# A change to a kernel

A Trainium2 kernel in raw Bass. Each change is traced through the code before it is run; then its result is given, and at the end why.

## The inputs

From the reference program:

~~~python
D_MODEL = 1024
BATCH = 1
SEQ = 1024
DEPTH = 2
GRID_W = 64
CTX_LEN = 256
EPS = 1e-6
NEG_INF = -1e30
HEAD_DIM = 64
N_Q_HEADS = (D_MODEL // 2) // HEAD_DIM
N_KV_HEADS = N_Q_HEADS // 4
Q_GROUP = N_Q_HEADS // N_KV_HEADS
WINDOW = 128
BLOCK = 128
ROPE_BASE = 10000.0
ATT_WIDTH = N_Q_HEADS * HEAD_DIM
KV_WIDTH = N_KV_HEADS * HEAD_DIM
GM_WIDTH = D_MODEL // 2
GM_GROUPS = 8
GM_GROUP_DIM = GM_WIDTH // GM_GROUPS
CHUNK = 128
Q_END = ATT_WIDTH
KV_END = Q_END + 2 * KV_WIDTH
IN_WIDTH = KV_END + 2 * GM_WIDTH
MIX_WIDTH = ATT_WIDTH + GM_WIDTH
POOL_SIZES = (2, 4, 8, 16)
POOL_GROUPS = len(POOL_SIZES)
POOL_GROUP_DIM = D_MODEL // POOL_GROUPS
D_FF_DENSE = 256 * ((8 * D_MODEL // 3 + 255) // 256)
N_EXPERTS = 8
TOP_K = 2
D_FF_EXPERT = 7 * D_MODEL // 2
N_EVEN = (DEPTH + 1) // 2
N_ODD = DEPTH // 2
kernel_name = "hybrid_window_gmlp_pool_moe_dit"
_drawn_inputs = setup_inputs
def setup_inputs(seed: int = 0) -> dict:
    key = jax.random.key(seed)
    ks = jax.random.split(key, 24)
    D = D_MODEL
    f32 = jnp.float32
    nrm = lambda k, shp, s: jax.random.normal(k, shp, f32) * s
    return {
        "x": nrm(ks[0], (BATCH, SEQ, D), 1.0),
        "c": nrm(ks[1], (BATCH, D), 1.0),
        "ctx": nrm(ks[2], (BATCH, CTX_LEN, D), 1.0),
        "c_ctx": nrm(ks[3], (D,), 1.0),
        "w_ada": nrm(ks[4], (DEPTH, D, 6 * D), D ** -0.5),
        "b_ada": nrm(ks[5], (DEPTH, 6 * D), 0.02),
        "w_in": nrm(ks[6], (N_EVEN, D, IN_WIDTH), D ** -0.5),
        "attn_sink": nrm(ks[7], (N_EVEN, N_Q_HEADS), 1.0),
        "gm_gain": 1.0 + nrm(ks[8], (N_EVEN, GM_WIDTH), 0.1),
        "gm_w_s": nrm(ks[9], (N_EVEN, GM_GROUPS, CHUNK, CHUNK), CHUNK ** -0.5),
        "gm_b_s": 1.0 + nrm(ks[10], (N_EVEN, GM_GROUPS, CHUNK), 0.1),
        "w_out": nrm(ks[11], (N_EVEN, MIX_WIDTH, D), MIX_WIDTH ** -0.5),
        "ffn_w_gate": nrm(ks[12], (N_EVEN, D, D_FF_DENSE), D ** -0.5),
        "ffn_w_up": nrm(ks[13], (N_EVEN, D, D_FF_DENSE), D ** -0.5),
        "ffn_w_down": nrm(ks[14], (N_EVEN, D_FF_DENSE, D), D_FF_DENSE ** -0.5),
        "pool_w": nrm(ks[15], (N_ODD, POOL_GROUPS, POOL_GROUP_DIM, POOL_GROUP_DIM), POOL_GROUP_DIM ** -0.5),
        "pool_scale": 1.0 + nrm(ks[16], (N_ODD, D), 0.1),
        "router_w": nrm(ks[17], (N_ODD, D, N_EXPERTS), D ** -0.5),
        "moe_w_gate": nrm(ks[18], (N_ODD, N_EXPERTS, D, D_FF_EXPERT), D ** -0.5),
        "moe_w_up": nrm(ks[19], (N_ODD, N_EXPERTS, D, D_FF_EXPERT), D ** -0.5),
        "moe_w_down": nrm(ks[20], (N_ODD, N_EXPERTS, D_FF_EXPERT, D), D_FF_EXPERT ** -0.5),
        "final_gain": 1.0 + nrm(ks[21], (D,), 0.1),
    }
def setup_inputs(seed=0):
    import zlib
    import numpy as np
    out = dict(_drawn_inputs(seed))
    spreads = {}
    factors = {'attn_sink': 31.127}
    for name, (base, spread) in spreads.items():
        noise = np.random.default_rng([zlib.crc32(name.encode()), seed]).standard_normal(out[name].shape)
        drawn = base * np.exp(spread * noise) if base else spread * noise
        out[name] = __import__('jax').numpy.asarray(drawn.astype(out[name].dtype))
    for name, factor in factors.items():
        out[name] = (out[name] * factor).astype(out[name].dtype)
    return out
~~~

## The kernel

This version passes the check below. Parts that the changes do not touch are left out, as marked.

~~~python
from contextlib import ExitStack
import numpy as np
import concourse.bass as bass
from concourse import mybir
P = 128
D = 1024
SEQ = 1024
CTX_LEN = 256
DEPTH = 2
GRID_W = 64
EPS = 1e-6
NEG_INF = -1e30
HEAD = 64
Q_HEADS = D // 2 // HEAD
KV_WIDTH = Q_HEADS // 4 * HEAD
Q_END = Q_HEADS * HEAD
KV_END = Q_END + 2 * KV_WIDTH
GM_GROUPS = 8
WINDOW = 128
POOL_SIZES = (2, 4, 8, 16)
ROPE_BASE = 10000.0
FF_DENSE = 2816
FF_EXPERT = 3584
N_EXPERTS = 8
TOP_K = 2
REST_VECTORS = [(0, v) for v in range(2, 6)] + [(1, v) for v in range(6)]
KD = D // P
TX = SEQ // P
TC = CTX_LEN // P
CHUNK_FF = 256
FB = CHUNK_FF // P
TOKENS = 512
TILES_PASS = TOKENS // P
ROUND = 32
WIDTHS = (128, 160) + tuple(range(256, TOKENS + 1, ROUND))
MAX_PASSES = N_EXPERTS + (TOP_K * SEQ - N_EXPERTS) // TOKENS
MAX_PASSES_PAD = 16
SLOT_TILES = MAX_PASSES * TILES_PASS
LISTED_TILES = SLOT_TILES + TILES_PASS
def constants():
    f = np.float32
    out = {"ident": np.eye(P, dtype=f), "ones": np.ones((P, P), f)}
    axis = HEAD // 2
    inv = (f(ROPE_BASE) ** (-np.arange(0, axis, 2, dtype=f) / f(axis))).astype(f)
    t = np.arange(SEQ)
    angle = np.stack([(t // GRID_W).astype(f)[:, None] * inv, (t % GRID_W).astype(f)[:, None] * inv], 1)
    cos, sin = np.cos(angle).astype(f), np.sin(angle).astype(f)
    out["cos"] = np.stack([cos, cos], 2).reshape(SEQ, HEAD)
    out["sin"] = np.stack([-sin, sin], 2).reshape(SEQ, HEAD)
    q, k = np.arange(P)[:, None], np.arange(-P, 2 * P)[None, :]
    out["mask"] = np.where(abs(k - q) <= WINDOW, 0.0, NEG_INF).astype(f)
    full = np.zeros((len(POOL_SIZES), SEQ, SEQ), f)
    for g, w in enumerate(POOL_SIZES):
        for i in range(SEQ):
            lo, hi = max(i - w // 2, 0), min(i + (w - 1 - w // 2), SEQ - 1) + 1
            full[g, lo:hi, i] = f(1.0) / f(hi - lo)
            full[g, i, i] -= f(1.0)
    tile = [slice(i * P, (i + 1) * P) for i in range(TX)]
    out["band"] = np.stack([full[:, tile[i], tile[i]] for i in (0, 1, TX - 1)], 1)
    out["edge"] = np.stack([full[:, tile[0], tile[1]], full[:, tile[1], tile[0]]], 1)
    out["before"] = np.triu(np.ones((P, P), f), 1)
    out["count_up"] = np.arange(MAX_PASSES_PAD, dtype=f)
    out["width_starts"] = np.array((0,) + WIDTHS[:-1], f)
    out["half_starts"] = (np.arange(TOKENS // ROUND) * 2 * ROUND).astype(f)
# ... lines 65 to 71 left out
    def sem(name):
        used.append(nc.alloc_semaphore(f"{phase}_{name}"))
        return used[-1]
    ctx.callback(clear)
    return sem
def modulation_phase(nc, mod, dram, keep):
    F, R = mybir.dt.float32, mybir.dt.float32r
    ACT, ALU = mybir.ActivationFunctionType, mybir.AluOpType
    ctx = ExitStack()
    with ctx:
        def sb(n, s, d=F):
            return ctx.enter_context(nc.sbuf_tensor(f"mod_{n}", s, d))
# ... lines 84 to 88 left out
        sem = phase_semaphores(nc, ctx, "mod")
# ... lines 90 to 102 left out
        x_full = sb("x_full", [P, 2, TOKENS])
        wide_ps = [ps(f"wide{i}", [P, 512]) for i in range(2)]
        col_ps = [ps(f"col{i}", [P, 4, 2]) for i in range(2)]
        turn_ps = [ps(f"turn{i}", [P, TOKENS]) for i in range(3)]
        small_ld, x_ld = sem("small_ld"), [sem(f"x_ld{i}") for i in range(3)]
# ... lines 108 to 111 left out
        turned, whole, rounded, split = sem("turned"), sem("whole"), sem("rounded"), sem("split")
# ... lines 113 to 128 left out
        def _(pool):
            x_tiles = mod["x"].rearrange("a (t p) d -> p (a t) d", p=P)
            pool.dma_start(x_sb[:, 0:4, :], x_tiles[:, 0:4, :]).then_inc(x_ld[0], 16)
            pool.dma_start(x_sb[:, 4:TX, :], x_tiles[:, 4:TX, :]).then_inc(x_ld[1], 16)
            pool.dma_start(x_sb[:, TX:TX + TC, :], mod["ctx"].rearrange("a (t p) d -> p (a t) d", p=P)).then_inc(x_ld[2], 16)
# ... lines 134 to 173 left out
        def _(act):
            act.wait_ge(small_ld, 48)
            act.activation(c_silu[:, :, :], c_col[:, :, :], ACT.Silu).then_inc(silu, 1)
            for t in range(TX + TC):
                act.wait_ge(x_ld[min(t // 4, 2)], 16)
# ... lines 179 to 184 left out
            for t in range(TX + TC):
                act.activation(x_sb[:, t, :], x_sb[:, t, :], ACT.Copy, scale=rstd[:, t:t + 1]).then_inc(normed, 1)
            act.wait_ge(col_out, CHUNKS)
            i = 0
            for first, tiles, col in GROUPS:
                w = tiles * P
                for k in range(KD):
                    act.wait_ge(turned, i + 1)
                    if i >= 2:
                        act.wait_ge(split, i - 1)
# ... lines 195 to 198 left out
                    act.activation(keep["x_hi"][:, k, first * P:first * P + w], x_full[:, i % 2, 0:w], ACT.Copy)\
                       .then_inc(rounded, 1)
                    i += 1
        @block.vector
        def _(dve):
# ... lines 204 to 231 left out
            for first, tiles, _ in GROUPS:
                for k in range(KD):
                    dve.wait_ge(rounded, i + 1)
                    here = slice(first * P, (first + tiles) * P)
                    dve.tensor_tensor(keep["x_lo"][:, k, here], x_full[:, i % 2, 0:tiles * P],
                                      keep["x_hi"][:, k, here].bitcast(F), ALU.subtract).then_inc(split, 1)
                    i += 1
def projection_phase(nc, w_in, dram, keep):
    F, R = mybir.dt.float32, mybir.dt.float32r
    ACT, ALU = mybir.ActivationFunctionType, mybir.AluOpType
    ctx = ExitStack()
    with ctx:
        def sb(n, s, d=F):
            return ctx.enter_context(nc.sbuf_tensor(f"proj_{n}", s, d))
# ... lines 246 to 250 left out
        sem = phase_semaphores(nc, ctx, "proj")
        W = 256
        raw = [sb(f"raw{i}", [P, KD, W]) for i in range(2)]
        w_hi = [sb(f"w_hi{i}", [P, KD, W], R) for i in range(2)]
        w_lo = [sb(f"w_lo{i}", [P, KD, W], R) for i in range(2)]
# ... lines 256 to 264 left out
        rounded, split, mm, turned, turned_out, ready, chain, squared = (
            sem(n) for n in ("rounded", "split", "mm", "turned", "turned_out", "ready", "chain", "squared"))
# ... lines 267 to 275 left out
        def _(sp):
            rows = w_in.rearrange("a (k p) f -> p (a k) f", p=P)
            for i, piece in enumerate(PIECES):
                if i >= 2:
                    sp.wait_ge(split, i - 1)
                to, done = raw[i % 2], raw_ld[i % 2]
# ... lines 282 to 297 left out
        def _(pe):
# ... lines 299 to 308 left out
            for u, (i, t) in enumerate(UNITS):
                pe.wait_ge(split, i + 1)
# ... lines 311 to 324 left out
        def _(act):
            def round_piece(i):
# ... lines 327 to 329 left out
                act.activation(w_hi[i % 2][:, :, :], raw[i % 2][:, :, :], ACT.Copy).then_inc(rounded, 1)
            def copy_turned(u):
# ... lines 332 to 334 left out
                if piece[0] == "q":
                    to = keep["q_t"][:, 2 * int(piece[1]):2 * int(piece[1]) + 2, t * P:(t + 1) * P]
                    act.activation(to, turn_ps[i % 2][:, :, :], ACT.Copy, scale=float(HEAD) ** -0.5).then_inc(turned_out, 1)
                else:
                    act.activation(keep["k_t"][:, t * P:(t + 1) * P], turn_ps[i % 2][:, 0, :], ACT.Copy).then_inc(turned_out, 1)
# ... lines 340 to 359 left out
        def _(dve):
# ... lines 361 to 365 left out
            def rest(i):
                dve.wait_ge(rounded, i + 1)
                dve.tensor_tensor(w_lo[i % 2][:, :, :], raw[i % 2][:, :, :], w_hi[i % 2][:, :, :].bitcast(F), ALU.subtract)\
                   .then_inc(split, 1)
            def rotate(u, t, heads, to):
# ... lines 371 to 376 left out
                for s in range(2):
# ... lines 378 to 380 left out
                    last = dve.tensor_tensor(o, x, y.to_broadcast([P, heads, 2, HEAD // 4]), ALU.mult)
# ... lines 382 to 410 left out
def attention_phase(nc, sink, w_ada, dram, keep):
    F = mybir.dt.float32
    ACT, ALU, AX = mybir.ActivationFunctionType, mybir.AluOpType, mybir.AxisListType
    ctx = ExitStack()
    with ctx:
        def sb(n, s, d=F):
            return ctx.enter_context(nc.sbuf_tensor(f"att_{n}", s, d))
# ... lines 418 to 422 left out
        sem = phase_semaphores(nc, ctx, "att")
# ... lines 424 to 594 left out
        def _(act):
# ... lines 596 to 608 left out
            def divide(s):
# ... lines 610 to 614 left out
                act.activation(prob[b][:, 0:last - first], prob[b][:, 0:last - first], ACT.Copy, scale=inverse[b][:, :])\
                   .then_inc(scaled, 1)
                act.wait_ge(far_exp, s + 1)
                act.activation(prob[b][:, 3 * P:3 * P + CTX], prob[b][:, 3 * P:3 * P + CTX], ACT.Copy, scale=inverse[b][:, :])\
                   .then_inc(scaled, 1)
            def copy_turned(s):
# ... lines 621 to 626 left out
                act.activation(prob_t[g % 2][:, 0:(last - first) // P, h, :],
                               near_t[:, 0:last - first].rearrange("p (a q) -> p a q", q=P), ACT.Copy).then_inc(near_copied, 1)
                act.wait_ge(far_turned, s + 1)
                act.activation(prob_t[g % 2][:, 3:3 + TC, h, :], far_t[:, 0:CTX].rearrange("p (a q) -> p a q", q=P), ACT.Copy)\
# ... lines 631 to 639 left out
def modulation_rest_phase(nc, b_ada, w_out, dram, keep):
    F = mybir.dt.float32
    ACT, ALU = mybir.ActivationFunctionType, mybir.AluOpType
    ctx = ExitStack()
    with ctx:
        def sb(n, s):
            return ctx.enter_context(nc.sbuf_tensor(f"rest_{n}", s, F))
        sem = phase_semaphores(nc, ctx, "rest")
# ... lines 648 to 657 left out
        KB = 2
        BLOCKS = KD // KB
        raw = [sb(f"raw{i}", [P, KB, D]) for i in range(2)]
        raw_ld, rounded, split = [sem(f"raw_ld{i}") for i in range(2)], sem("rounded"), sem("split")
        block = ctx.enter_context(nc.Block())
        @block.sync
        def _(sp):
# ... lines 665 to 672 left out
            for b in range(BLOCKS):
                if b >= 2:
                    sp.wait_ge(split, b - 1)
                sp.dma_start(raw[b % 2][:, :, :], blocks[:, b * KB:(b + 1) * KB, :]).then_inc(raw_ld[b % 2], 16)
# ... lines 677 to 695 left out
        def _(act):
            for b in range(BLOCKS):
                act.wait_ge(raw_ld[b % 2], 16 * (b // 2 + 1))
                act.activation(keep["w_out_hi"][:, b * KB:(b + 1) * KB, :], raw[b % 2][:, :, :], ACT.Copy).then_inc(rounded, 1)
        @block.vector
        def _(dve):
# ... lines 702 to 709 left out
            for b in range(BLOCKS):
                dve.wait_ge(rounded, b + 1)
                dve.tensor_tensor(keep["w_out_lo"][:, b * KB:(b + 1) * KB, :], raw[b % 2][:, :, :],
                                  keep["w_out_hi"][:, b * KB:(b + 1) * KB, :].bitcast(F), ALU.subtract).then_inc(split, 1)
# ... lines 714 to 719 left out
def mixer_output_phase(nc, gm, dram, keep):
    F, R = mybir.dt.float32, mybir.dt.float32r
    ACT, ALU = mybir.ActivationFunctionType, mybir.AluOpType
    ctx = ExitStack()
    with ctx:
        def sb(n, s, d=F):
            return ctx.enter_context(nc.sbuf_tensor(f"mix_{n}", s, d))
# ... lines 727 to 731 left out
        sem = phase_semaphores(nc, ctx, "mix")
# ... lines 733 to 740 left out
        cat_hi = [sb(f"cat_hi{i}", [P, KD, P], R) for i in range(2)]
        cat_lo = [sb(f"cat_lo{i}", [P, KD, P], R) for i in range(2)]
# ... lines 743 to 751 left out
        ld, x_ld = sem("ld"), [sem(f"x_ld{i}") for i in range(2)]
# ... lines 753 to 765 left out
        def _(sp):
# ... lines 767 to 769 left out
            for t in range(TX):
                if t >= 2:
                    sp.wait_ge(x_ok, t - 1)
                sp.dma_start(x_in[t % 2][:, :], x_tiles[t]).then_inc(x_ld[t % 2], 16)
# ... lines 774 to 821 left out
        def _(act):
            for i in range(2):
                act.wait_ge(w_turned, i + 1)
                act.activation(w_s_t[:, 4 * i:4 * i + 4, :], turn_ps[i][:, :, :], ACT.Copy).then_inc(w_copied, 1)
            act.wait_ge(mean_ok, 1)
            act.activation(root[:, :], mean[:, :], ACT.Sqrt).then_inc(rooted, 1)
            def round_cat(t):
                for half in range(2):
# ... lines 830 to 833 left out
                    act.activation(cat_hi[t % 2][:, 4 * half:4 * half + 4, :], by_feature(t, half), ACT.Copy)\
                       .then_inc(cat_rounded, 1)
            def norm(t):
# ... lines 837 to 845 left out
                act.activation(x_norm[t % 2][:, :], x_new[t % 2][:, :], ACT.Copy, scale=srstd[:, t:t + 1]).then_inc(x_normed, 1)
# ... lines 847 to 852 left out
        def _(dve):
# ... lines 854 to 872 left out
            def rest_cat(t):
                for half in range(2):
                    dve.wait_ge(cat_rounded, 2 * t + half + 1)
                    dve.tensor_tensor(cat_lo[t % 2][:, 4 * half:4 * half + 4, :], by_feature(t, half),
                                      cat_hi[t % 2][:, 4 * half:4 * half + 4, :].bitcast(F), ALU.subtract).then_inc(cat_split, 1)
            def add(t):
# ... lines 879 to 886 left out
                dve.wait_ge(x_ld[t % 2], 16 * (t // 2 + 1))
# ... lines 888 to 906 left out
def pool_phase(nc, pool_w, pool_scale, ident, dram):
    F = mybir.dt.float32
    ACT, ALU = mybir.ActivationFunctionType, mybir.AluOpType
    ctx = ExitStack()
    with ctx:
        def sb(n, s, d=F):
            return ctx.enter_context(nc.sbuf_tensor(f"pool_{n}", s, d))
# ... lines 914 to 918 left out
        sem = phase_semaphores(nc, ctx, "pool")
# ... lines 920 to 1016 left out
        def _(act):
# ... lines 1018 to 1023 left out
            def copy(t):
                for half in range(2):
# ... lines 1026 to 1028 left out
                    act.activation(diff[t % 2][:, half * 512:(half + 1) * 512], diff_ps[half][:, :], ACT.Copy)\
                       .then_inc(copied, 1)
            def copy_turned(t):
                for half in range(2):
# ... lines 1033 to 1035 left out
                    act.activation(diff_t[t % 2][:, 4 * half:4 * half + 4, :], turn_ps[half][:, :, :], ACT.Copy)\
                       .then_inc(turned_out, 1)
            def norm(t):
# ... lines 1039 to 1043 left out
                act.activation(x_norm[t % 2][:, :], x[:, t, :], ACT.Copy, scale=rstd[:, TX + t:TX + t + 1]).then_inc(normed, 1)
# ... lines 1045 to 1091 left out
def routing_phase(nc, router_w, dram, keep):
    F, I = mybir.dt.float32, mybir.dt.int32
    ACT, ALU, AX = mybir.ActivationFunctionType, mybir.AluOpType, mybir.AxisListType
    ctx = ExitStack()
    with ctx:
        def sb(n, s, d=F):
            return ctx.enter_context(nc.sbuf_tensor(f"route_{n}", s, d))
# ... lines 1099 to 1103 left out
        sem = phase_semaphores(nc, ctx, "route")
        E = N_EXPERTS
        router = sb("router", [P, KD, E])
        before = sb("before", [P, P])
        ones = sb("ones", [P, P])
        expert_of = sb("expert_of", [P, E])
# ... lines 1110 to 1112 left out
        h = [sb(f"h{i}", [P, TOKENS]) for i in range(2 * KD)]
# ... lines 1114 to 1133 left out
        count, above, table_f = sb("count", [P, M]), sb("above", [P, M, len(WIDTHS)]), sb("table_f", [P, 2, M])
        width_of = sb("width_of", [P, len(WIDTHS)])
        half_of, halves = sb("half_of", [P, TOKENS // ROUND]), sb("halves", [P, E, TOKENS // ROUND])
        zeros = sb("zeros", [P, LISTED_TILES], I)
        turn_ps = [ps(f"turn{i}", [P, TOKENS]) for i in range(3)]
        logit_t_ps = [ps(f"logit_t{g}", [P, TOKENS]) for g in range(2)]
# ... lines 1140 to 1142 left out
        x_ld = [sem(f"x_ld{g}") for g in range(2)]
# ... lines 1144 to 1149 left out
        def _(sp):
            for g in range(2):
                sp.dma_start(x[:, 4 * g:4 * g + 4, :], dram["xn"][g * TOKENS:(g + 1) * TOKENS, :].rearrange("(t p) d -> p t d", p=P))\
                  .then_inc(x_ld[g], 16)
            for to, name in ((before[:, :], "before"), (ones[:, :], "ones"), (keep["tokens"][:, :], "tokens")):
                sp.dma_start(to, dram[name]).then_inc(ld, 16)
            sp.dma_start(expert_of[:, :], dram["count_up"][0:E].partition_broadcast(P)).then_inc(ld, 16)
# ... lines 1157 to 1167 left out
        def _(pe):
# ... lines 1169 to 1176 left out
            for g in range(2):
                pe.wait_ge(x_ld[g], 16)
# ... lines 1179 to 1207 left out
        def _(dve):
# ... lines 1209 to 1215 left out
            for g in range(2):
                dve.wait_ge(logit_t_mm, g + 1)
                dve.tensor_copy(logits_t[:, g * TOKENS:(g + 1) * TOKENS], logit_t_ps[g][0:E, :]).then_inc(logit_t_out, 1)
# ... lines 1219 to 1228 left out
            for i in range(TOP_K):
                m = dve.tensor_tensor(chosen[i][:, :, :], best_f[:, :, i:i + 1].to_broadcast([P, TX, E]),
                                      over_tiles(expert_of[:, :]), ALU.is_equal)
            link(m)
            dve.tensor_tensor(either[:, :, :], chosen[0][:, :, :], chosen[1][:, :, :], ALU.add).then_inc(either_ok, 1)
            dve.tensor_tensor(gap[:, :], best[:, :, 1], best[:, :, 0], ALU.subtract).then_inc(gap_ok, 1)
# ... lines 1235 to 1246 left out
            dve.tensor_scalar(small["over"][:, :], chose, float(TOKENS), None, ALU.is_gt)
            dve.tensor_tensor(halves[:, :, :], chose.unsqueeze(2).to_broadcast([P, E, TOKENS // ROUND]),
                              half_of[:, :].unsqueeze(1).to_broadcast([P, E, TOKENS // ROUND]), ALU.is_gt)
# ... lines 1250 to 1252 left out
            link(dve.tensor_scalar(small["gap2"][:, :], small["half"][:, :], float(-ROUND), float(TOKENS), ALU.mult, ALU.add))
            link(dve.tensor_tensor(small["gap2"][:, :], small["gap2"][:, :], small["over"][:, :], ALU.mult))
            link(dve.tensor_scalar(small["room"][:, :], small["gap2"][:, :], -1.0, float(TOKENS), ALU.mult, ALU.add))
# ... lines 1256 to 1258 left out
            link(dve.tensor_tensor(starts[:, :], ends[:, :], small["passes"][:, :], ALU.subtract))
# ... lines 1260 to 1262 left out
            link(dve.scalar_tensor_tensor(slots[:, :, :], over_tiles(starts[:, :]), float(TOKENS), ranks[:, :, :],
# ... lines 1264 to 1273 left out
            link(dve.tensor_tensor(part[:, :, :], by_expert(starts[:, :]), by_pass, ALU.subtract))
# ... lines 1275 to 1280 left out
            link(dve.tensor_tensor(part[:, :, :], here[:, :, :], by_expert(expert_of[:, :]), ALU.mult))
            dve.reduce_sum(table_f[:, 0, :], part[:, :, :], AX.X)
            link(dve.tensor_tensor(above[:, :, :], count[:, :].unsqueeze(2).to_broadcast([P, M, len(WIDTHS)]),
                                   width_of[:, :].unsqueeze(1).to_broadcast([P, M, len(WIDTHS)]), ALU.is_gt))
# ... lines 1285 to 1287 left out
def output_phase(nc, final_gain, dram, keep, out):
    F = mybir.dt.float32
    ACT, ALU = mybir.ActivationFunctionType, mybir.AluOpType
    ctx = ExitStack()
    with ctx:
        def sb(n, s, d=F):
            return ctx.enter_context(nc.sbuf_tensor(f"out_{n}", s, d))
        sem = phase_semaphores(nc, ctx, "out")
# ... lines 1296 to 1303 left out
        x_ld = [sem(f"x_ld{t}") for t in range(TX)]
# ... lines 1305 to 1308 left out
        def _(sp):
            sp.dma_start(gain[:, :], final_gain.partition_broadcast(P)).then_inc(ld, 16)
            for t in range(TX):
                sp.dma_start(x[:, t, :], dram["x3"][t * P:(t + 1) * P, :]).then_inc(x_ld[t], 16)
# ... lines 1313 to 1334 left out
        def _(dve):
            def add(t):
                dve.wait_ge(x_ld[t], 16)
# ... lines 1338 to 1344 left out
                dve.wait_ge(squared, t + 1)
                dve.tensor_scalar(mean[:, t:t + 1], sums[:, t:t + 1], 1.0 / D, EPS, ALU.mult, ALU.add).then_inc(mean_ok, 1)
                dve.wait_ge(rooted, t + 1)
                dve.reciprocal(rstd[:, t:t + 1], root[:, t:t + 1]).then_inc(ready, 1)
                dve.wait_ge(ready, t + 1)
                if t >= 2:
                    dve.wait_ge(stored[t % 2], 16 * (t // 2))
                dve.scalar_tensor_tensor(result[t % 2][:, :], x[:, t, :], rstd[:, t:t + 1], gain[:, :], ALU.mult, ALU.mult)\
                   .then_inc(done, 1)
            add(0)
            dve.wait_ge(ld, 16)
            for t in range(TX):
                if t + 1 < TX:
                    add(t + 1)
                norm(t)
def expert_mlp_phase(nc, name, shape, weights, columns, ident, rows_of, y_rows, table, prepare=None):
    F, R = mybir.dt.float32, mybir.dt.float32r
    ACT, ALU, AX = mybir.ActivationFunctionType, mybir.AluOpType, mybir.AxisListType
    passes, C = shape
    gate_w, up_w, down_w = weights
    ctx = ExitStack()
    with ctx:
        def sb(n, s, d=F):
            return ctx.enter_context(nc.sbuf_tensor(f"{name}_{n}", s, d))
        def ps(n):
            return ctx.enter_context(nc.psum_tensor(f"{name}_{n}", [P, TOKENS], F))
        def in_place(n, s):
            raw = nc.alloc_sbuf_tensor_at(f"{name}_raw_{n}", s, F, offset=nc.sbuf_base)
            return sb(n, s, R), raw
        sem = phase_semaphores(nc, ctx, name)
        g_hi = [sb(f"g_hi{i}", [P, KD, CHUNK_FF], R) for i in range(2)]
        g_lo, raw_g = zip(*(in_place(f"g_lo{i}", [P, KD, CHUNK_FF]) for i in range(2)))
        u_hi = [sb(f"u_hi{i}", [P, KD, CHUNK_FF], R) for i in range(2)]
        u_lo, raw_u = zip(*(in_place(f"u_lo{i}", [P, KD, CHUNK_FF]) for i in range(2)))
        d_hi = [sb(f"d_hi{i}", [P, FB, D], R) for i in range(2)]
        d_lo, raw_d = zip(*(in_place(f"d_lo{i}", [P, FB, D]) for i in range(2)))
        x_rows = sb("x_rows", [P, TILES_PASS, D])
        x = sb("x", [P, KD, 2, TOKENS], R)
        h_full = sb("h_full", [P, FB, TOKENS])
        x_full = h_full
        h = [sb(f"h{i}", [P, FB, 2, TOKENS], R) for i in range(2)]
        y_t = sb("y_t", [P, KD, TOKENS])
        y_out = sb("y_out", [P, 2, D])
        g_ps = [ps(f"g{f}") for f in range(FB)]
        u_ps = [ps(f"u{f}") for f in range(FB)]
        y_ps = [ps(f"y{i}") for i in range(4)]
        x_ps = [g_ps[0], u_ps[0], g_ps[1], u_ps[1]]
        g_loaded, u_loaded, d_loaded = ([sem(f"{n}_ld{i}") for i in range(2)] for n in "gud")
        x_loaded, all_stored = (sem(n) for n in ("x_ld", "all_st"))
        y_stored = [sem(f"y_st{i}") for i in range(2)]
        g_rounded, u_rounded, d_rounded = (sem(n) for n in ("g_rnd", "u_rnd", "d_rnd"))
        g_split, u_split, d_split = (sem(n) for n in ("g_spl", "u_spl", "d_spl"))
        x_turned, x_rounded, x_whole, x_split = (sem(n) for n in ("x_t", "x_rnd", "x_wh", "x_spl"))
        g_done, u_done, silu_done, h_whole, h_rounded, h_split = (sem(n) for n in ("g_mm", "u_mm", "silu", "h_wh", "h_rnd", "h_spl"))
        halves_added, y_whole = sem("halves"), sem("y_wh")
        y_done, y_added, y_turned, y_left, y_right = (sem(n) for n in ("y_mm", "y_add", "y_t2", "y_l", "y_r"))
        W0, U0, X0, H0, Y0, A0, T0, O0 = 1, 2 * FB, KD, FB, 2 * KD, 4, KD, TILES_PASS
        block = ctx.enter_context(nc.Block())
        def each_pass(eng, body):
            if table is None:
                for p in range(passes):
                    body(p)
                return
            with eng.Fori(0, passes) as p:
                width_no = eng.value_load(table[0:1, 1, bass.ds(p, 1)], min_val=0, max_val=len(WIDTHS))
                with eng.If(width_no > 0):
                    body(p)
                    eng.nop()
        def each_width(eng, who, body):
            if table is None:
                for p in range(passes):
                    body(p, TOKENS, False)
                return
            this = bass.OrderedEngineSet([eng.engine])
            counter = nc.alloc_registers(f"{name}_{who}_pass", engines=this)
# ... lines 1420 to 1438 left out
            with nc.body(head, valid_engines=this):
                p = nc.snap(counter, min_val=0, max_val=passes - 1)
                width_no = eng.value_load(table[0:1, 1, bass.ds(p, 1)], min_val=0, max_val=len(WIDTHS))
                eng.br_cond(width_no <= 0, on_true=tail, on_false=node(1, len(WIDTHS)))
                tree(1, len(WIDTHS))
                with nc.body(tail, valid_engines=this):
                    nc.regs_add(counter, counter, 1)
                    nc.br_lt(counter, passes, on_true=head, on_false=f"{end}_far", engines=this)
                with nc.body(f"{end}_far", valid_engines=this):
                    eng.br(end)
                for k, width in enumerate(WIDTHS):
                    with nc.body(node(k + 1, k + 1), valid_engines=this):
                        body(p, width, 2 * width < TOKENS - 2 * ROUND)
                        eng.br(tail)
            nc.switch_bb(end)
        def has_next(p):
            return table is not None or p + 1 < passes
        def parity(p, c):
            return (c if table is not None else p * C + c) % 2
        def chunk_pairs(eng, p, first, last, body):
            pairs = (last - first + 1) // 2
            with eng.Fori(0, pairs) as i:
                body(2 * i + first, parity(p, first))
                body(2 * i + first + 1, parity(p, first + 1))
            for c in range(first + 2 * pairs, last + 1):
                body(c, parity(p, c))
        @block.sync
        def _(sp):
            def pick(w, expert, lo_row, rows, lo_col, cols):
                if table is None:
                    return w[0, bass.ds(lo_row, rows), bass.ds(lo_col, cols)]
# ... lines 1470 to 1476 stand in the diff
                             .rearrange("(k p) f -> p k f", p=P)).then_inc(u_loaded[par], 16)
            def load_down(p, c, par, expert):
                sp.wait_ge(y_done, (p * C + c - 1) * KD + Y0)
                sp.dma_start(raw_d[par][:, :, :], pick(down_w, expert, c * CHUNK_FF, CHUNK_FF, 0, D)
                             .rearrange("(b p) d -> p b d", p=P)).then_inc(d_loaded[par], 16)
            def expert_of(p):
                if table is None:
                    return 0
                return sp.value_load(table[0:1, 0, bass.ds(p, 1)], min_val=0, max_val=gate_w.shape[0] - 1)
            def one_pass(p):
                expert = expert_of(p)
                def step(c, par):
                    load_in(p, c, par, expert)
                    load_down(p, c - 1, 1 - par, expert)
                chunk_pairs(sp, p, 1, C - 1, step)
                if has_next(p):
                    load_in(p + 1, 0, parity(p + 1, 0), expert_of(p + 1))
                load_down(p, C - 1, parity(p, C - 1), expert)
            if table is None:
                sp.wait_ge(x_loaded, TILES_PASS * 16)
            load_in(0, 0, 0, expert_of(0))
            each_pass(sp, one_pass)
        @block.gpsimd
        def _(pool):
            pool.sem_inc(x_turned, X0)
            def fetch(p):
                pool.wait_ge(x_turned, p * KD + X0)
                for t in range(TILES_PASS):
                    rows_of(pool, p, t, x_rows[:, t, :]).then_inc(x_loaded, 16)
            def one_pass(p):
                if has_next(p):
                    fetch(p + 1)
            if prepare:
                prepare(pool)
            fetch(0)
            each_pass(pool, one_pass)
        @block.tensor
        def _(pe):
            pe.sem_inc(u_done, U0)
            pe.sem_inc(y_done, Y0)
            def turn_rows(p, k):
                if k == 0:
                    pe.wait_ge(x_loaded, (p + 1) * TILES_PASS * 16)
                    pe.wait_ge(silu_done, p * C * FB + H0)
                    pe.wait_ge(h_whole, p * C * FB + H0)
                if k >= 4:
                    pe.wait_ge(x_whole, p * KD + k - 3)
# ... lines 1524 to 1535 left out
            def hidden(p, c, par, width, narrow):
                n = p * C + c
                if type(c) is int and c == 0:
                    pe.wait_ge(x_split, (p + 1) * KD + 2)
                for f in range(FB):
                    for bank, w_hi, w_lo, split, freed, done in (
                            (g_ps[f], g_hi[par], g_lo[par], g_split, silu_done, g_done),
                            (u_ps[f], u_hi[par], u_lo[par], u_split, h_whole, u_done)):
                        if f == 0:
                            pe.wait_ge(split, n + W0 + 1)
                        pe.wait_ge(freed, n * FB + f - FB + 1 + H0)
# ... lines 1547 to 1550 left out
            def down(p, c, par, width, narrow, ready_next=False):
                n = p * C + c
# ... lines 1553 to 1557 left out
                pe.wait_ge(d_split, n + W0 + 1)
                pe.wait_ge(h_split, (n + 1) * FB + H0)
                for db in range(KD):
# ... lines 1561 to 1563 left out
                    for f in range(FB):
                        wh, wl = (w[:, f, db * P:(db + 1) * P] for w in (d_hi[par], d_lo[par]))
                        last = product(y_ps[db % 4], wh, wl, h[par][:, f, :, :], width, narrow, f == 0, f == FB - 1)
                    last.then_inc(y_done, 1)
# ... lines 1568 to 1574 left out
                    for half in range(2):
                        bank = y_ps[(2 * t + half) % 4]
                        for j in range(4):
                            last = pe.transpose(bank[:, j * P:(j + 1) * P], y_t[:, 4 * half + j, t * P:(t + 1) * P],
                                                ident[:, :])
                        final = t == tiles - 1 and half == 1
                        last.then_inc(y_turned, KD - (2 * tiles - 1) if final else 1)
            def one_pass(p, width, narrow):
                hidden(p, 0, parity(p, 0), width, narrow)
                def step(c, par):
                    hidden(p, c, par, width, narrow)
                    down(p, c - 1, 1 - par, width, narrow)
                chunk_pairs(pe, p, 1, C - 1, step)
                down(p, C - 1, parity(p, C - 1), width, narrow, has_next(p))
                turn_result(p, width)
            for k in range(KD):
                turn_rows(0, k)
            each_width(pe, "pe", one_pass)
        @block.scalar
        def _(act):
            act.sem_inc(silu_done, H0)
            act.sem_inc(y_left, O0)
            for i in range(2):
                act.sem_inc(y_stored[i], 16)
            def round_up(n, par, raw, hi, loaded, rounded, freed, count):
                act.wait_ge(freed, count)
                act.wait_ge(loaded[par], (n - par) * 8 + 16)
                act.activation(hi[par][:, :, :], raw[par][:, :, :], ACT.Copy).then_inc(rounded, 1)
            def round_g(p, c, par):
                n = p * C + c
                round_up(n, par, raw_g, g_hi, g_loaded, g_rounded, u_done, (n - 1) * FB + U0)
            def round_u(p, c, par):
                n = p * C + c
                round_up(n, par, raw_u, u_hi, u_loaded, u_rounded, u_done, (n - 1) * FB + U0)
            def round_d(p, c, par):
                n = p * C + c
                round_up(n, par, raw_d, d_hi, d_loaded, d_rounded, y_done, (n - 1) * KD + Y0)
            def silu(p, c, f, width, narrow):
                n = p * C + c
                if narrow:
                    act.wait_ge(halves_added, 2 * (n * FB + f) + 1)
                    gate = h_full[:, f, 0:width]
                else:
                    act.wait_ge(g_done, n * FB + f + 1)
                    act.wait_ge(h_split, n * FB + f - FB + 1 + H0)
                    gate = g_ps[f][:, 0:width]
                act.activation(h_full[:, f, 0:width], gate, ACT.Silu).then_inc(silu_done, 1)
            def round_hidden(p, c, par, f, width):
                n = p * C + c
                act.wait_ge(h_whole, n * FB + f + 1 + H0)
                act.wait_ge(y_done, (n - 1) * KD + Y0)
                act.activation(h[par][:, f, 0, 0:width], h_full[:, f, 0:width], ACT.Copy).then_inc(h_rounded, 1)
            def ready_tokens(p):
                act.wait_ge(u_done, p * C * FB + U0)
                act.wait_ge(h_split, p * C * FB + H0)
                for k in range(KD):
# ... lines 1631 to 1635 left out
                    act.activation(x[:, k, 0, :], x_full[:, k % 2, :], ACT.Copy).then_inc(x_rounded, 1)
            def one_pass(p, width, narrow):
                def step(c, par, round_next=True):
                    if round_next:
                        round_g(p, c + 1, 1 - par)
                    silu(p, c, 0, width, narrow)
                    if round_next:
                        round_u(p, c + 1, 1 - par)
                    round_hidden(p, c, par, 0, width)
                    silu(p, c, 1, width, narrow)
                    round_hidden(p, c, par, 1, width)
                    round_d(p, c, par)
                chunk_pairs(act, p, 0, C - 2, step)
                step(C - 1, parity(p, C - 1), has_next(p))
# ... lines 1650 to 1652 left out
                for t in range(TILES_PASS):
                    if t < tiles:
                        act.wait_ge(y_turned, p * KD + 2 * t + 1 + T0)
                        act.wait_ge(y_stored[t % 2], (p * (TILES_PASS // 2) + t // 2 + 1) * 16)
                        act.activation(y_out[:, t % 2, 0:D // 2], y_ps[2 * t % 4][:, :], ACT.Copy)\
# ... lines 1658 to 1666 left out
            round_g(0, 0, 0)
            round_u(0, 0, 0)
            if table is not None:
                ready_tokens(0)
            each_width(act, "act", one_pass)
            ran = passes if table is None else act.value_load(table[0:1, 0, 15:16], min_val=1, max_val=passes)
            for i in range(2):
                act.wait_ge(y_stored[i], (ran * (TILES_PASS // 2) + 1) * 16)
            act.sem_inc(all_stored, 1)
        @block.vector
        def _(dve):
            if table is not None:
                dve.memset(y_t[:, :, :], 0.0).then_inc(y_added, A0)
                dve.wait_ge(y_added, A0)
            else:
                dve.sem_inc(y_added, A0)
            dve.sem_inc(g_split, W0)
            dve.sem_inc(u_split, W0)
            dve.sem_inc(d_split, W0)
            dve.sem_inc(h_whole, H0)
            dve.sem_inc(h_split, H0)
            dve.sem_inc(x_split, 2)
            dve.sem_inc(y_right, O0)
            dve.sem_inc(y_turned, T0)
            def rest(n, par, raw, hi, lo, rounded, split):
                dve.wait_ge(rounded, n + 1)
                dve.tensor_tensor(lo[par][:, :, :], raw[par][:, :, :], hi[par][:, :, :].bitcast(F), ALU.subtract).then_inc(split, 1)
            def rest_g(p, c, par):
                rest(p * C + c, par, raw_g, g_hi, g_lo, g_rounded, g_split)
            def rest_u(p, c, par):
                rest(p * C + c, par, raw_u, u_hi, u_lo, u_rounded, u_split)
            def rest_d(p, c, par):
                rest(p * C + c, par, raw_d, d_hi, d_lo, d_rounded, d_split)
            def add_halves(to, bank, width):
                dve.reduce_sum(to, bank[:, 0:2 * width].rearrange("p (s w) -> p w s", s=2), AX.X).then_inc(halves_added, 1)
            def add_gate(p, c, f, width):
                n = p * C + c
                dve.wait_ge(g_done, n * FB + f + 1)
                dve.wait_ge(h_split, n * FB + f - FB + 1 + H0)
                add_halves(h_full[:, f, 0:width], g_ps[f], width)
            def add_up(p, c, f, width):
                dve.wait_ge(u_done, (p * C + c) * FB + f + 1 + U0)
                add_halves(h_full[:, f, TOKENS // 2:TOKENS // 2 + width], u_ps[f], width)
            def whole(p, c, f, width, narrow):
                n = p * C + c
                up = u_ps[f][:, 0:width]
                if narrow:
                    up = h_full[:, f, TOKENS // 2:TOKENS // 2 + width]
                    dve.wait_ge(halves_added, 2 * (n * FB + f) + 2)
                dve.wait_ge(silu_done, n * FB + f + 1 + H0)
                dve.wait_ge(u_done, n * FB + f + 1 + U0)
                dve.tensor_tensor(h_full[:, f, 0:width], h_full[:, f, 0:width], up, ALU.mult)\
                   .then_inc(h_whole, 1)
            def rest_hidden(p, c, par, f, width):
                n = p * C + c
                dve.wait_ge(h_rounded, n * FB + f + 1)
                dve.tensor_tensor(h[par][:, f, 1, 0:width], h_full[:, f, 0:width], h[par][:, f, 0, 0:width].bitcast(F),
                                  ALU.subtract).then_inc(h_split, 1)
            def add(p, c, db, cols, first=False):
                n = p * C + c
                dve.wait_ge(y_done, n * KD + db + 1 + Y0)
# ... lines 1728 to 1735 left out
            def split_tokens(p, k):
                dve.wait_ge(x_rounded, p * KD + k + 1)
                dve.tensor_tensor(x[:, k, 1, :], x_full[:, k % 2, :], x[:, k, 0, :].bitcast(F),
                                  ALU.subtract).then_inc(x_split, 1)
            def one_pass(p, width, narrow):
                cols = 2 * width if narrow else width
                if not narrow and table is not None:
                    dve.sem_inc(halves_added, 2 * C * FB)
                def step(c, par, share=2, rest_next=True):
                    if narrow:
                        add_gate(p, c, 0, width)
                    if rest_next:
                        rest_g(p, c + 1, 1 - par)
                    if narrow:
                        add_up(p, c, 0, width)
                    whole(p, c, 0, width, narrow)
                    if narrow:
                        add_gate(p, c, 1, width)
                        rest_hidden(p, c, par, 0, width)
                    if rest_next:
                        rest_u(p, c + 1, 1 - par)
                    if narrow:
                        add_up(p, c, 1, width)
                    else:
                        rest_hidden(p, c, par, 0, width)
                    whole(p, c, 1, width, narrow)
                    if share == 1:
                        dve.wait_ge(y_turned, p * KD + T0)
                    if share:
                        for db in range(2):
                            add(p, c - 1, db, cols, share == 1)
                    rest_hidden(p, c, par, 1, width)
                    if share:
                        for db in range(2, 5):
                            add(p, c - 1, db, cols, share == 1)
                    rest_d(p, c, par)
                    if share:
                        for db in range(5, KD):
                            add(p, c - 1, db, cols, share == 1)
                step(0, parity(p, 0), 0)
                step(1, parity(p, 1), 1)
                chunk_pairs(dve, p, 2, C - 2, step)
                step(C - 1, parity(p, C - 1), 2, has_next(p))
# ... lines 1779 to 1781 left out
                for db in range(KD):
                    if has_next(p) and db + 2 < KD:
                        split_tokens(p + 1, db + 2)
                    add(p, C - 1, db, cols)
                if narrow:
                    dve.wait_ge(y_added, (p + 1) * C * KD + A0)
                    dve.tensor_tensor(y_t[:, :, 0:width], y_t[:, :, 0:width], y_t[:, :, width:cols], ALU.add)\
                       .then_inc(y_whole, 1)
                else:
                    dve.wait_ge(y_added, (p + 1) * C * KD + A0)
# ... lines 1792 to 1807 left out
def backbone(nc, a, tables, out):
    F, R, I = mybir.dt.float32, mybir.dt.float32r, mybir.dt.int32
# ... lines 1810 to 1814 left out
    with outer:
        outer.enter_context(nc.allow_non_contiguous_dma(reason="small vectors and tables, one number to a partition"))
        def sb(stack, n, s, d=F):
            return stack.enter_context(nc.sbuf_tensor(n, s, d))
# ... lines 1819 to 1834 left out
        with left:
# ... lines 1836 to 1838 left out
            with right:
                with tokens_side:
                    for name in ("x_hi", "x_lo"):
                        keep[name] = tokens_side.enter_context(nc.sbuf_tensor(name, [P, KD, SEQ + CTX_LEN], R))
# ... lines 1843 to 1850 left out
                with nc.sbuf_tensor("mod_sum", [P, len(REST_VECTORS), D], F) as keep["mod_sum"]:
                    with right_short:
                        attention_phase(nc, a["attn_sink"], a["w_ada"], dram, keep)
                    for name in ("w_out_hi", "w_out_lo"):
                        keep[name] = right.enter_context(nc.sbuf_tensor(name, [P, KD, D], R, side="right"))
# ... lines 1856 to 1861 left out
        expert_mlp_phase(nc, "ffn", (SEQ // TOKENS, FF_DENSE // CHUNK_FF), (a["ffn_w_gate"], a["ffn_w_up"], a["ffn_w_down"]),
# ... lines 1863 to 1878 left out
        experts = tuple(w.rearrange("a e r c -> (a e) r c") for w in (a["moe_w_gate"], a["moe_w_up"], a["moe_w_down"]))
        expert_mlp_phase(nc, "moe", (MAX_PASSES, FF_EXPERT // CHUNK_FF), experts, keep["moe_cols"], keep["ident"], slot_tile,
# ... lines 1881 to 1901 left out
~~~

## The check

Each version is built for the chip and then run in the instruction-level simulator with its race detector on. The run must end, and the outputs must be finite and agree with the reference within bounds. A version can fail by a data race, a semaphore race, a deadlock, NaN or inf, wrong values, a read of memory that it has not written, or a refusal by the build. The simulator fills memory that was never written with NaN and refuses most reads of bytes that still belong to an earlier tile.

## Change 1, to the kernel above

~~~diff
--- before.py
+++ after.py
@@ -1470,7 +1470,7 @@
                 return w[bass.ds(expert, 1), bass.ds(lo_row, rows), bass.ds(lo_col, cols)].rearrange("a r c -> (a r) c")
             def load_in(p, c, par, expert):
                 n = p * C + c
-                sp.wait_ge(u_done, (n - 1) * FB + U0)
+                sp.wait_ge(u_split, n - 1 + W0)
                 sp.dma_start(raw_g[par][:, :, :], pick(gate_w, expert, 0, D, c * CHUNK_FF, CHUNK_FF)
                              .rearrange("(k p) f -> p k f", p=P)).then_inc(g_loaded[par], 16)
                 sp.dma_start(raw_u[par][:, :, :], pick(up_w, expert, 0, D, c * CHUNK_FF, CHUNK_FF)
~~~

### Trace

1. The diff has one hunk with one changed line. In `load_in(p, c, par, expert)` on the sync queue, `sp.wait_ge(u_done, (n - 1) * FB + U0)` becomes `sp.wait_ge(u_split, n - 1 + W0)`. It guards the two loads into `raw_g[par]` and `raw_u[par]`, and touches semaphores `u_done` (PE) and `u_split` (DVE). No shape, bank or index changes.

2. Meaning of the old wait. FB = 2 and U0 = 2 * FB = 4. `pe.sem_inc(u_done, U0)` seeds 4, and `hidden` names `u_done` as the done semaphore of each `u_ps[f]` bank; `whole` waits `n * FB + f + 1 + U0`, so each chunk adds 2. After hidden chunk m the value is (m + 1) * 2 + 4. The threshold (n - 1) * 2 + 4 is therefore reached when chunk n - 2 has finished its matmuls.

3. Meaning of the new wait. W0 = 1, `dve.sem_inc(u_split, W0)` seeds 1, and `rest` adds 1 per chunk. After `rest_u` of chunk m the value is m + 2. The threshold n is reached when `rest_u` of chunk n - 2 has finished. Values: n = 0 waits for 0, n = 1 for 1 (the seed), n = 2 for 2, n = 7 for 7.

4. Which bytes does the load overwrite? `in_place` does `raw = nc.alloc_sbuf_tensor_at(..., offset=nc.sbuf_base)` and then `return sb(n, s, R), raw`, so `raw_g[i]` and `g_lo[i]` share the same bytes, and so do `raw_u[i]` and `u_lo[i]`. The load for chunk n into parity n % 2 destroys the `g_lo` and `u_lo` of chunk n - 2.

5. Who still reads those bytes? `hidden` passes `g_lo[par]` and `u_lo[par]` as operands, and for f == 0 does `pe.wait_ge(split, n + W0 + 1)`. For chunk 0 that is `u_split` >= 2. The sync queue's wait for load 2 is also `u_split` >= 2. The same increment that lets PE begin using `u_lo[0]` lets the DMA overwrite it, and `g_lo[0]` with it.

6. Does an earlier wait on the sync queue close this? Before `load_in` of chunk 2 stand `load_in` of chunk 1 (value 1) and `load_down` of chunk 0, whose wait is (0 - 1) * KD + 2 * KD = KD, met by the seed 2 * KD. Nothing there waits for hidden 0. In the first pass `hidden` also waits on `x_split`, which can only delay PE further.

7. A middle trip, c = 7 in pass 0: before it the queue executed `load_down` of chunk 5, waiting `y_done` >= 4 * KD + Y0, so `down` of chunk 4 is complete. Checking this against step order: step c runs `load_in(c)` then `load_down(c - 1)`, so step 6 indeed ran `load_down(5)`. Its count means downs 0 to 3 are done (4 * KD beyond the seed), not down 4; the earlier sentence is corrected. PE issues `hidden(c)` then `down(c - 1)`, so down 3 follows hidden 4 and precedes hidden 5. Load 7 overwrites parity 1, read by hidden 5. That read is still unordered.

8. Does DVE order it indirectly? `rest_u` of chunk 5 runs in DVE step 4, after `whole(p, 4, 0)`, which needs `u_done` for chunk 4, f = 0. That proves part of hidden 4 only; hidden 5 is later. The DMA side is covered by separate AXI ports, and the Trainium skill's DMA page leaves ordering to semaphores the issuing engine waits on, so nothing else holds the load back.

9. Do later guards help? `round_up` still waits `u_done` for chunk n - 2, but that protects `g_hi` and `u_hi`, after the load has already been issued. `rest` also follows `rounded`. Neither delays the DMA.

10. The last load of a pass, `load_in(p + 1, 0, ...)`, has n = (p + 1) * C and waits for `rest_u` of chunk C - 2. The preceding `load_down(C - 2)` again proves downs through C - 4, so hidden C - 3. Hidden C - 2 is uncovered: same fault.

11. Other outcomes. Deadlock: the new wait is weaker in the cycle, and `rest_u(n - 2)` never depends on load n. Semaphore race: `u_split` is raised by DVE alone, in its order. Build: a wait for 0 at n = 0 is trivial.

12. Weighing: the PE reads of `g_lo`/`u_lo` and the DMA writes into the same bytes are unordered from chunk 2 of the dense phase onward, released by the same increment. Wrong values could follow, but the race detector meets the overlap first. Forecast: a data race.

Verdict before the run: it fails with a data race (chance of passing: 3 in 100).

### Result

The version failed with a data race.

~~~text
RaceCondition: Single-core race (core 0)
WRITE(ffn_raw_g_lo0_6705) without proper synchronization with prior op READ(ffn_g_lo0) which is PE instruction #2669, but this WRITE is only synchronized with PE instructions through #2666. The current op is SDMA packets on HWDGE queue of SP (qSPDynamicHW) engines 0,1,2,3,4,5,6,7,8,9,10,11,12,13,14,15 (#91 on engine 0).
Prior Instruction I-6894 :  PE Matmult out=[dt.float32@ffn_g0_set:[[512, 128], [1, 512]]] in=[dt.float32r@ffn_x_set:[[8192, 128], [1, 512]], dt.float32r@ffn_g_lo0_set:[[2048, 128], [1, 128]]] start_tensor_calc=False stop_tensor_calc=False tile_size=(128, 128) tile_position=(0, 0) 
Current Instruction I-6755 :  SP DMACopy out=[dt.float32@ffn_raw_g_lo0_6705_set:[[2048, 128], [256, 8], [1, 256]], R64[SP_bcreg0_lo:SP_bcreg0_hi]] in=[dt.float32@in_ffn_w_gate_set:R[SP_tmp_6753][[2816, 128], [360448, 8], [1, 256]], R64[SP_bcreg0_lo:SP_bcreg0_hi]] queue=qSPDynamicHW mode=Copy oob_is_err=True cce_op=AluOpType.bypass single_packet=False ant_dge_precooked=True  update:S[ffn_g_ld0]+=16
~~~

## Why change 1 failed

Another version passed the same check. Against the failing version (the hunks that bear on the fault; 2 others are left out):

~~~diff
--- before.py
+++ after.py
@@ -1368,16 +1368,16 @@
             return ctx.enter_context(nc.sbuf_tensor(f"{name}_{n}", s, d))
         def ps(n):
             return ctx.enter_context(nc.psum_tensor(f"{name}_{n}", [P, TOKENS], F))
-        def in_place(n, s):
-            raw = nc.alloc_sbuf_tensor_at(f"{name}_raw_{n}", s, F, offset=nc.sbuf_base)
-            return sb(n, s, R), raw
         sem = phase_semaphores(nc, ctx, name)
+        raw_g = sb("raw_g", [P, KD, CHUNK_FF])
+        raw_u = sb("raw_u", [P, KD, CHUNK_FF])
+        raw_d = sb("raw_d", [P, FB, D])
         g_hi = [sb(f"g_hi{i}", [P, KD, CHUNK_FF], R) for i in range(2)]
-        g_lo, raw_g = zip(*(in_place(f"g_lo{i}", [P, KD, CHUNK_FF]) for i in range(2)))
+        g_lo = [sb(f"g_lo{i}", [P, KD, CHUNK_FF], R) for i in range(2)]
         u_hi = [sb(f"u_hi{i}", [P, KD, CHUNK_FF], R) for i in range(2)]
-        u_lo, raw_u = zip(*(in_place(f"u_lo{i}", [P, KD, CHUNK_FF]) for i in range(2)))
+        u_lo = [sb(f"u_lo{i}", [P, KD, CHUNK_FF], R) for i in range(2)]
         d_hi = [sb(f"d_hi{i}", [P, FB, D], R) for i in range(2)]
-        d_lo, raw_d = zip(*(in_place(f"d_lo{i}", [P, FB, D]) for i in range(2)))
+        d_lo = [sb(f"d_lo{i}", [P, FB, D], R) for i in range(2)]
         x_rows = sb("x_rows", [P, TILES_PASS, D])
         x = sb("x", [P, KD, 2, TOKENS], R)
         h_full = sb("h_full", [P, FB, TOKENS])
@@ -1468,33 +1467,33 @@
                 if table is None:
                     return w[0, bass.ds(lo_row, rows), bass.ds(lo_col, cols)]
                 return w[bass.ds(expert, 1), bass.ds(lo_row, rows), bass.ds(lo_col, cols)].rearrange("a r c -> (a r) c")
-            def load_in(p, c, par, expert):
+            def load_in(p, c, expert):
                 n = p * C + c
-                sp.wait_ge(u_split, n - 1 + W0)
-                sp.dma_start(raw_g[par][:, :, :], pick(gate_w, expert, 0, D, c * CHUNK_FF, CHUNK_FF)
-                             .rearrange("(k p) f -> p k f", p=P)).then_inc(g_loaded[par], 16)
-                sp.dma_start(raw_u[par][:, :, :], pick(up_w, expert, 0, D, c * CHUNK_FF, CHUNK_FF)
-                             .rearrange("(k p) f -> p k f", p=P)).then_inc(u_loaded[par], 16)
-            def load_down(p, c, par, expert):
-                sp.wait_ge(y_done, (p * C + c - 1) * KD + Y0)
-                sp.dma_start(raw_d[par][:, :, :], pick(down_w, expert, c * CHUNK_FF, CHUNK_FF, 0, D)
-                             .rearrange("(b p) d -> p b d", p=P)).then_inc(d_loaded[par], 16)
+                sp.wait_ge(g_split, n + W0)
+                sp.dma_start(raw_g[:, :, :], pick(gate_w, expert, 0, D, c * CHUNK_FF, CHUNK_FF)
+                             .rearrange("(k p) f -> p k f", p=P)).then_inc(g_loaded, 16)
+                sp.wait_ge(u_split, n + W0)
+                sp.dma_start(raw_u[:, :, :], pick(up_w, expert, 0, D, c * CHUNK_FF, CHUNK_FF)
+                             .rearrange("(k p) f -> p k f", p=P)).then_inc(u_loaded, 16)
+            def load_down(p, c, expert):
+                sp.wait_ge(d_split, p * C + c + W0)
+                sp.dma_start(raw_d[:, :, :], pick(down_w, expert, c * CHUNK_FF, CHUNK_FF, 0, D)
+                             .rearrange("(b p) d -> p b d", p=P)).then_inc(d_loaded, 16)
             def expert_of(p):
                 if table is None:
                     return 0
                 return sp.value_load(table[0:1, 0, bass.ds(p, 1)], min_val=0, max_val=gate_w.shape[0] - 1)
             def one_pass(p):
                 expert = expert_of(p)
-                def step(c, par):
-                    load_in(p, c, par, expert)
-                    load_down(p, c - 1, 1 - par, expert)
-                chunk_pairs(sp, p, 1, C - 1, step)
+                with sp.Fori(1, C) as c:
+                    load_in(p, c, expert)
+                    load_down(p, c - 1, expert)
                 if has_next(p):
-                    load_in(p + 1, 0, parity(p + 1, 0), expert_of(p + 1))
-                load_down(p, C - 1, parity(p, C - 1), expert)
+                    load_in(p + 1, 0, expert_of(p + 1))
+                load_down(p, C - 1, expert)
             if table is None:
                 sp.wait_ge(x_loaded, TILES_PASS * 16)
-            load_in(0, 0, 0, expert_of(0))
+            load_in(0, 0, expert_of(0))
             each_pass(sp, one_pass)
         @block.gpsimd
         def _(pool):
@@ -1598,8 +1597,8 @@
                 act.sem_inc(y_stored[i], 16)
             def round_up(n, par, raw, hi, loaded, rounded, freed, count):
                 act.wait_ge(freed, count)
-                act.wait_ge(loaded[par], (n - par) * 8 + 16)
-                act.activation(hi[par][:, :, :], raw[par][:, :, :], ACT.Copy).then_inc(rounded, 1)
+                act.wait_ge(loaded, (n + 1) * 16)
+                act.activation(hi[par][:, :, :], raw[:, :, :], ACT.Copy).then_inc(rounded, 1)
             def round_g(p, c, par):
                 n = p * C + c
                 round_up(n, par, raw_g, g_hi, g_loaded, g_rounded, u_done, (n - 1) * FB + U0)
@@ -1690,7 +1689,7 @@
             dve.sem_inc(y_turned, T0)
             def rest(n, par, raw, hi, lo, rounded, split):
                 dve.wait_ge(rounded, n + 1)
-                dve.tensor_tensor(lo[par][:, :, :], raw[par][:, :, :], hi[par][:, :, :].bitcast(F), ALU.subtract).then_inc(split, 1)
+                dve.tensor_tensor(lo[par][:, :, :], raw[:, :, :], hi[par][:, :, :].bitcast(F), ALU.subtract).then_inc(split, 1)
             def rest_g(p, c, par):
                 rest(p * C + c, par, raw_g, g_hi, g_lo, g_rounded, g_split)
             def rest_u(p, c, par):
~~~

`in_place` puts `raw_g[i]` on the bytes of `g_lo[i]`, and `raw_u[i]` on `u_lo[i]`. The load of chunk n therefore overwrites the low parts of chunk n - 2. The changed line, `sp.wait_ge(u_split, n - 1 + W0)`, is met once DVE has written `u_lo` of chunk n - 2, which is when PE may start reading those low parts, not when it has finished. The passing kernel's `sp.wait_ge(u_done, (n - 1) * FB + U0)` protected them: it required both f of chunk n - 2.

The message shows this pair: the SP write of `ffn_raw_g_lo0_6705` against PE #2669 reading `ffn_g_lo0`, with PE synchronized only through #2666. It names no chunk. Likely it is the load of chunk 2 against `hidden` of chunk 0.

The repair removes the sharing: separate `raw_g`, `raw_u` and `raw_d`, one of each. Waiting `g_split` or `u_split` for `n + W0` means `rest` of chunk n - 1 has finished with the raw buffer. The `lo` buffers are now rewritten only by `rest`, behind `rounded`, and `round_up` first waits `u_done` for gate and up and `y_done` for down. That is a cure.

The deciding rule is from the code: in-place bytes are free only after their last reader. A chip could be harmed as well (not run): the DMA page gives completion semaphores as the ordering available, and nothing here makes the load wait for the matmul.

The trace in hindsight. The forecast was right, by the real cause. Steps 4 and 5 decided it: shared bytes, and `u_split` >= 2 for both PE's `u_lo[0]` read and load 2.

Recounted: U0 = 4; `u_split` is m + 2 after `rest_u` of chunk m; the threshold is n; load 2's earlier `load_down` wait is KD against a seed of 2 * KD.

Step 7 opened falsely with "so `down` of chunk 4 is complete"; `4 * KD + Y0` proves downs 0 to 3, as the same step then corrects. Steps 8 to 10 hold.

The result settles that no indirect order covers `g_lo0`. Whether the `u_lo` pair would also be reported is not run. The matmuls that read the low parts and raise `u_done` stand in left-out lines of `hidden`; steps 2 and 5 inferred them from the printed operands and waits, and the message confirms the read of `g_lo0`.

To carry over. When a DMA's wait is moved to another semaphore and its destination aliases a compute operand, check that the new count proves the last read of those bytes by the slowest engine, not the write that makes them ready.
